# A change to a kernel

A Trainium2 kernel in Tile. Each change is traced through the code before it is run; then its result is given, and at the end why.

## The inputs

From the reference program:

~~~python
D_MODEL = 2048
BATCH = 1
SEQ = 256
DEPTH = 1
ATT_HEADS = 16
ATT_KV_HEADS = 2
HEAD_DIM = 64
ATT_WIDTH = ATT_HEADS * HEAD_DIM
KV_WIDTH = ATT_KV_HEADS * HEAD_DIM
GROUP = ATT_HEADS // ATT_KV_HEADS
WINDOW = 128
BLOCK = 128
ROT_DIM = HEAD_DIM // 4
ROPE_THETA = 500000.0
HG_HEADS = 8
HG_EXPAND = 128
HG_HEAD_V = 128
HG_F_WIDTH = HG_HEADS * HG_EXPAND
HG_V_WIDTH = HG_HEADS * HG_HEAD_V
CHUNK = 64
N_LB = DEPTH + 1
FFN_HIDDEN = ((8 * D_MODEL // 3 + 255) // 256) * 256
N_MOD = 6
IN_COLS = ATT_WIDTH + 2 * KV_WIDTH + 2 * HG_F_WIDTH + 2 * HG_V_WIDTH + 2 * D_MODEL
EPS = 1e-6
DEPTH_2 = 2
N_MIXERS = 2
GRID_W = 64
N_META = 16
NORM_EPS = 1e-6
ATTN_HEADS = 16
ATTN_KV_HEADS = 8
ATTN_GROUP = ATTN_HEADS // ATTN_KV_HEADS
ATTN_HEAD_DIM = 128
ATTN_WIDTH = ATTN_HEADS * ATTN_HEAD_DIM
ATTN_KV_WIDTH = ATTN_KV_HEADS * ATTN_HEAD_DIM
ATTN_IN = 2 * ATTN_WIDTH + 2 * ATTN_KV_WIDTH
Q_BLOCK = 128
ROPE_THETA_2 = 10000.0
ROPE_AXIS_DIM = ATTN_HEAD_DIM // 2
GLA_HEADS = 4
def setup_inputs(seed=0):
    out = dict(first_inputs(seed))
    for name, value in second_inputs(seed + 1).items():
        if name != "x":
            out[name + "_2"] = value
    return out
def setup_inputs(seed=0):
    import zlib
    import numpy as np
    out = dict(_drawn_inputs(seed))
    spreads = {}
    factors = {'hg_lower_bounds': 2.785,
     'attn_q_norm_2': 8.0,
     'attn_k_norm_2': 8.0,
     'gla_o_norm_2': 26.086,
     'post_norm_2': 2.746}
    for name, (base, spread) in spreads.items():
        noise = np.random.default_rng([zlib.crc32(name.encode()), seed]).standard_normal(out[name].shape)
        drawn = base * np.exp(spread * noise) if base else spread * noise
        out[name] = __import__('jax').numpy.asarray(drawn.astype(out[name].dtype))
    for name, factor in factors.items():
        out[name] = (out[name] * factor).astype(out[name].dtype)
    return out
~~~

## The kernel

This version passes the check below. Parts that the changes do not touch are left out, as marked.

~~~python
from contextlib import ExitStack
import concourse.bass as bass
import concourse.tile as tile
from concourse import mybir
from concourse._compat import with_exitstack
F32 = mybir.dt.float32
F32R = mybir.dt.float32r
I32 = mybir.dt.int32
U8 = mybir.dt.uint8
AF = mybir.ActivationFunctionType
ALU = mybir.AluOpType
AX = mybir.AxisListType
PSUM = bass.MemoryType.PSUM
D = 2048
S = 256
META = 16
T2 = S + META
KT = D // 128
# ... lines 19 to 37 stand in the diff
    _n += _w
NVEC = _n
_FCOLS = {}
_n = 0
for _name, _w in [("ident", 128), ("ones", 128), ("perm1", 128), ("perm2", 128), ("cos2", T2),
                  ("sin2", T2), ("invf", 1), ("esel", 15)]:
    _FCOLS[_name] = (_n, _w)
    _n += _w
NFC = _n
NUC = 8 * 128 + 64
def _tile_chunks(ap, nk):
# ... lines 49 to 56 stand in the diff
    for n in range(KT):
        plan += _tile_chunks(a["w_out"][n], KT)
    plan += [a["w_fwave"][k] for k in range(KT)]
    i = 0
    for gi, gn in enumerate(FGROUPS):
# ... lines 62 to 74 left out
def body(ctx, tc, a, out, dbg=None):
    nc = tc.nc
    ctx.enter_context(tc.manual_schedule())
    cst = ctx.enter_context(tc.tile_pool(name="cst", bufs=1))
    wraw = ctx.enter_context(tc.tile_pool(name="wraw", bufs=NRAW))
    whp = ctx.enter_context(tc.tile_pool(name="whp", bufs=NSPLIT))
    wlp = ctx.enter_context(tc.tile_pool(name="wlp", bufs=NSPLIT))
# ... lines 82 to 85 left out
    ps = ctx.enter_context(tc.tile_pool(name="ps", bufs=8, space=PSUM))
    def bank(name):
        return ps.tile([128, 512], F32, tag="b", name=name)
    def slot(name, dt=F32):
        return slp.tile([128, 4 * T2], dt, tag="s", name=name)
    def slot4(name, dt=F32):
        return slot(name, dt)[:, :4 * S].rearrange("p (a t) -> p a t", a=4)
    def tiles(name, n, T, dt=F32):
        sl = {}
        class Lazy:
            def __getitem__(self, i):
# ... lines 97 to 102 stand in the diff
    def t2(name="t2", n=2, T=S):
        return t2p.tile([128, 2 * T2], F32, tag="t", name=name)[:, :n * T].rearrange(
            "p (a t) -> p a t", a=n)
    def small(name, n):
        return sm.tile([128, n], F32, tag=name, name=name)
    tt = nc.vector.tensor_tensor
    stt = nc.vector.scalar_tensor_tensor
    ts = nc.vector.tensor_scalar
    act = nc.scalar.activation
# ... lines 112 to 128 stand in the diff
    def C(name, i=0, n=None):
        o, w = _FCOLS[name]
        n = w - i if n is None else n
        return fc[:, o + i:o + i + n]
    ident = C("ident")
    ones = C("ones")
    identr = cst.tile([128, 128], F32R, name="identr")
# ... lines 136 to 143 stand in the diff
    raws, splits = {}, {}
    ptr = dict(dma=0, hi=0, lo=0, use=0)
    def dma_chunks(upto):
        while ptr["dma"] < min(upto, len(plan)):
            i = ptr["dma"]
            n = plan[i].shape[1]
            raws[i] = wraw.tile([128, CW], F32, tag="raw", name="raw")
            nc.sync.dma_start(out=raws[i][:, :n], in_=plan[i])
            ptr["dma"] += 1
    def split_hi(upto):
        while ptr["hi"] < min(upto, len(plan)):
# ... lines 155 to 157 left out
            wh = whp.tile([128, CW], F32R, tag="wh", name="wh")
# ... lines 159 to 161 left out
    def split_lo(upto):
        while ptr["lo"] < min(upto, len(plan)):
# ... lines 164 to 166 left out
            wl = wlp.tile([128, CW], F32R, tag="wl", name="wl")
# ... lines 168 to 171 left out
    def next_chunk():
        i = ptr["use"]
        ptr["use"] += 1
        split_lo(i + 1)
        split_hi(i + NSPLIT)
        return splits.pop(i)
    def later_chunks():
        i = ptr["use"]
        split_lo(i + NSPLIT - 1)
        dma_chunks(i + NSPLIT + 1)
    def mm3(o, wh, wl, xh, xl, first, last, skip=False):
        kw = dict(skip_group_check=True) if skip else {}
        nc.tensor.matmul(o, lhsT=wh, rhs=xh, start=first, stop=False, **kw)
# ... lines 185 to 192 stand in the diff
        try:
            return next(item[1])
# ... lines 195 to 210 stand in the diff
    def run(nk, hi, lo, T, evac, n):
        acc = bank("acc")
        kc = nk if nk <= 8 else nk // 2
        for k0 in range(0, nk, kc):
            wh, wl = next_chunk()
            for kk in range(kc):
                ks = slice(kk * 128, (kk + 1) * 128)
# ... lines 218 to 220 left out
            budget = kc * T * 3 / 2400.0 - kc * 128 / 960.0 - 0.07
# ... lines 222 to 224 left out
    def rsqrt(v, r, t):
        ts(out=t.bitcast(I32), in0=v.bitcast(I32), scalar1=1, scalar2=None,
           op0=ALU.arith_shift_right)
        ts(out=r.bitcast(I32), in0=t.bitcast(I32), scalar1=-1, scalar2=0x5F3759DF,
           op0=ALU.mult, op1=ALU.add)
        for _ in range(3):
            stt(out=t, in0=r, scalar=-0.5, in1=v, op0=ALU.mult, op1=ALU.mult)
            tt(out=t, in0=t, in1=r, op=ALU.mult)
            stt(out=r, in0=t, scalar=1.5, in1=r, op0=ALU.add, op1=ALU.mult)
# ... lines 234 to 237 left out
        ts(out=v[:, :nf], in0=src[:, :nf], scalar1=1.0 / width, scalar2=1e-6, op0=ALU.mult,
           op1=ALU.add)
# ... lines 240 to 243 left out
    def rstd_rows(acc, T, width):
        bl = blocks(T)
        n = len(bl)
        st = bank("st")
        v, r, w = small("rv", 4), small("rr", 4), small("rw", 4)
        for i, (o, m) in enumerate(bl):
            nc.tensor.matmul(st[:m, i:i + 1], lhsT=acc[:, o:o + m], rhs=ones[:, 0:1], start=True,
                             stop=True)
        if T % 128:
            nc.vector.memset(v, 1.0)
        mean_eps(v, st, T, 1, width)
        rsqrt(v[:, :n], r[:, :n], w[:, :n])
        dg = t2("dg", 3, 128)
        for i, (o, m) in enumerate(bl):
            ts(out=dg[:m, i, :m], in0=ident[:m, :m], scalar1=r[:m, i:i + 1], scalar2=None,
               op0=ALU.mult)
        yield 1.3
        rb = bank("rb")
        for i, (o, m) in enumerate(bl):
            nc.tensor.matmul(rb[:, o:o + m], lhsT=ones[:m, :], rhs=dg[:m, i, :m], start=True,
                             stop=True)
        return rb
    def now(gen):
        while True:
            try:
                next(gen)
            except StopIteration as e:
                return e.value
    def rstd_heads(ss, nh, T, back=True):
# ... lines 273 to 295 left out
    def pair(hi, lo, t, scale=None):
# ... lines 297 to 301 left out
        pair_lo(hi, lo, t, scale)
        yield 0.34
    def pair_lo(hi, lo, t, scale=None):
        if scale is None:
            tt(out=lo, in0=t, in1=hi.bitcast(F32), op=ALU.subtract)
# ... lines 307 to 460 stand in the diff
        ang, trn = t1("ang"), t1("trn")
        posi = t1("posi").bitcast(I32)
        nc.scalar.dma_start(out=posi, in_=a["pos"].partition_broadcast(128))
        yield 0.0
        nc.vector.tensor_copy(ang, posi)
        ts(out=ang, in0=ang, scalar1=C("invf"), scalar2=None, op0=ALU.mult)
        ts(out=trn, in0=ang, scalar1=0.15915494309189535, scalar2=12582912.0, op0=ALU.mult,
           op1=ALU.add)
        ts(out=trn, in0=trn, scalar1=12582912.0, scalar2=None, op0=ALU.subtract)
        yield 0.8
        for part in (6.25, 0.033203125, -1.7817820413520692e-05):
            stt(out=ang, in0=trn, scalar=-part, in1=ang, op0=ALU.mult, op1=ALU.add)
        ts(out=ang, in0=ang, scalar1=3.1415925, scalar2=-3.1415925, op0=ALU.min, op1=ALU.max)
# ... lines 474 to 479 stand in the diff
        run(KT, H1[0], H1[1], S, evac, n)
# ... lines 481 to 486 stand in the diff
            ts(out=Pg[:, i], in0=Pg[:, i], scalar1=lbt[:, 4, n:n + 1], scalar2=lbt[:, 3, n:n + 1],
               op0=ALU.mult, op1=ALU.add)
        key = slot4("key")
        S0 = slot("S0")[:, :1024].rearrange("p (h b t) -> p h b t", h=4, b=2)
# ... lines 491 to 496 left out
        def scores(lhs, rhs):
            out_ = []
            for pr in range(2):
                sb = bank("hgs")
                for i in range(4):
                    hd, b = pr * 2 + i // 2, i % 2
                    sl = slice(b * 128, (b + 1) * 128)
# ... lines 504 to 514 left out
        for lev in range(8):
# ... lines 516 to 537 left out
            if lev:
                tt(out=Rv[:, :, 0, :], in0=Rv[:, :, 0, :], in1=kv[:, :, 0, :], op=ALU.mult)
# ... lines 540 to 545 stand in the diff
                             rhs=Rt[:, i, 128:256], start=True, stop=True)
# ... lines 547 to 553 stand in the diff
                hd = pr * 2 + i
                o = ob[:, i * S:(i + 1) * S]
                vt = vtok[g][:, hd]
                nc.tensor.matmul(o[:, 0:128], lhsT=vt[:, 0], rhs=S0[:, hd, 0], start=True,
                                 stop=True)
                nc.tensor.matmul(o[:, 128:256], lhsT=vt[:, 0], rhs=SX[:, hd], start=True,
                                 stop=False)
# ... lines 561 to 567 stand in the diff
        ss = bank("hgq")
        for i in range(4):
            nc.tensor.matmul(ss[:4, :S], lhsT=C("esel", 7 - i, 4), rhs=sq[:, i], start=(i == 0),
                             stop=(i == 3))
        hr = yield from rstd_heads(ss, 4, S)
        for i in range(4):
            rb = bank("hrb")
            nc.tensor.matmul(rb[:, :S], lhsT=ident[:4, i:i + 1].to_broadcast([4, 128]), rhs=hr,
                             start=True, stop=True)
# ... lines 577 to 582 stand in the diff
            yield 0.0
# ... lines 584 to 615 stand in the diff
        for tb in range(2):
            w = 128 * (tb + 1)
            sc = bank("asc")
            m = maskr[:, 256 - w:].unsqueeze(1).to_broadcast([128, 2, w])
            nc.tensor.matmul(sc[:, :2 * w].rearrange("p (i w) -> p i w", i=2), lhsT=identr, rhs=m,
# ... lines 621 to 634 left out
        ts(out=mx[:, :, :, 2], in0=mx[:, :, :, 1], scalar1=-1.0, scalar2=None, op0=ALU.mult)
# ... lines 636 to 638 left out
        for tb in range(2):
            sv = two("s", tb)
            for i in range(2):
# ... lines 642 to 647 stand in the diff
        yield 0.3
        for tb in range(2):
# ... lines 650 to 653 left out
        for tb in range(2):
            w = 128 * (tb + 1)
            tp = bank("atp")
# ... lines 657 to 677 left out
        for i in range(2):
            pair_lo(oah[jq * 2 + i][p0], oal[jq * 2 + i][p0], ob[p0, i * S:(i + 1) * S])
        att["live"] -= 1
        yield 0.7
    def evac_gh(n, p):
# ... lines 683 to 701 stand in the diff
    gat = tiles("gat", 2 * KT, S)
    def evac_gate(n, p):
        act(out=gat[n], in_=p, func=AF.Tanh, scale=0.5)
    def proj(n):
        y2 = []
        for oph, opl in ((oah, oal), (ohh, ohl)):
            wh, wl = next_chunk()
            yb = bank("yp")
            for k in range(8):
                ks = slice(k * 128, (k + 1) * 128)
# ... lines 712 to 714 left out
            if len(y2) == 1:
                ta = t1()
                stt(out=ta, in0=gat[2 * n], scalar=1.0, in1=y2[0], op0=ALU.add, op1=ALU.mult)
                bg_step(1.0)
            else:
                tb = t1()
                stt(out=tb, in0=gat[2 * n + 1], scalar=1.0, in1=y2[1], op0=ALU.add, op1=ALU.mult)
# ... lines 722 to 734 stand in the diff
    dump("ohh", ohh[3].bitcast(F32))
    dump("mgh", hh[3][:, :S].bitcast(F32))
    def add_sq(acc, sq, n):
# ... lines 738 to 742 left out
    def evac_y(y, acc, T):
        def evac(n, p):
            nc.scalar.copy(y[n], p)
            sq = t1("sq", T)
# ... lines 747 to 752 left out
        tt(out=t, in0=rb[:, :T], in1=y[k], op=ALU.mult)
        stt(out=x[k][:, t0:], in0=t, scalar=col, in1=x[k][:, t0:], op0=ALU.mult, op1=ALU.add)
    def next_layer(y, yacc, Ty, ycol, Tx, xcol, G, T, evac):
        rb = now(rstd_rows(yacc, Ty, D))
        st = bank("xst")
        accs = [bank("wave") for _ in range(G)]
# ... lines 759 to 766 left out
        for k in range(KT):
# ... lines 768 to 770 left out
            wh, wl = next_chunk()
            for g in range(G):
                ks = slice(g * 128, (g + 1) * 128)
# ... lines 774 to 779 left out
        ts(out=v, in0=st[:, :Tx], scalar1=1.0 / D, scalar2=1e-6, op0=ALU.mult, op1=ALU.add)
        rsqrt(v, r2[:, :Tx], w)
        for g in range(G):
            evac(g, accs[g][:, :T])
    finish("pair")
    y, yacc = tiles("y", KT, S), t1("yacc")
    for n in range(KT):
        run(KT, H1[0], H1[1], S, evac_y(y, yacc, S), n)
    ada_finish(2 * KT)
    st_["rate"] = 0.1
    spawn(shift_columns(), "y")
    finish("y")
    ffc = cst.tile([128, 88], F32, name="ffc")
    ffs = {}
# ... lines 794 to 799 left out
        tt(out=t, in0=p[:, :S], in1=r2[:, :S], op=ALU.mult)
# ... lines 801 to 806 left out
        stt(out=m, in0=t, scalar=cc, in1=m, op0=ALU.add, op1=ALU.mult)
# ... lines 808 to 810 left out
        while j not in ffs:
            yield 0.0
        stt(out=t, in0=t, scalar=cc, in1=ffs.pop(j), op0=ALU.add, op1=ALU.mult)
# ... lines 814 to 827 left out
    def y2_sq(n):
        sq = t1("sq")
# ... lines 830 to 832 left out
    for gi, gn in enumerate(FGROUPS):
        zz["h"], zz["l"] = tiles("zh", gn, S, F32R), tiles("zl", gn, S, F32R)
        n0 = 0
        if gi == 0:
            next_layer(y, yacc, S, lambda k: gcol[:, 1, k:k + 1], S,
                       lambda k: gcol[:, 2, k:k + 1], GF, TF, evac_ff)
            dump("x1", x[5])
            n0 = GF
        for n in range(n0, 2 * gn):
            run(KT, H2[0], H2[1], TF, evac_ff, n)
        finish("ff")
        zh, zl = zz["h"], zz["l"]
        for n in range(KT):
            run(gn, lambda k: zh[k], lambda k: zl[k], S, evac_part(gi), n)
    ada_finish()
    finish("y")
    T = T2
# ... lines 850 to 858 left out
        tt(out=t, in0=p, in1=r2[:, r], op=ALU.mult)
        return t
    def rope2(t, dst):
# ... lines 862 to 864 left out
        tt(out=u, in0=pq[:, :T], in1=C("sin2"), op=ALU.mult)
        tt(out=t, in0=t, in1=C("cos2"), op=ALU.mult)
        tt(out=dst, in0=t, in1=u, op=ALU.add)
    def key_head(n, t):
        sq = t1("sq", T)
        act(out=sq, in_=t, func=AF.Square)
# ... lines 871 to 876 stand in the diff
        rope2(t, kk2[n])
        yield 1.05
# ... lines 879 to 884 stand in the diff
                             start=True, stop=True)
            tt(out=kk2[i], in0=rb[:, :T], in1=kk2[i], op=ALU.mult)
# ... lines 887 to 901 left out
    def query_head(n, t):
        sq = t1("sq", T)
# ... lines 904 to 911 left out
        r = yield from rstd_heads(ss, 1, T, back=False)
# ... lines 913 to 918 stand in the diff
            sc = bank("sc2")
            nc.tensor.matmul(sc[:m, :T], lhsT=q[:, o:o + m], rhs=kk2[j], start=True, stop=True)
            scs.append(sc)
        for b, (o, m) in enumerate(tbs):
# ... lines 923 to 928 left out
        for b, (o, m) in enumerate(tbs):
            pe = t1("pe", T)
# ... lines 931 to 936 stand in the diff
        for b, (o, m) in enumerate(tbs):
            ts(out=pts[b][:m], in0=pts[b][:m], scalar1=mx[:m, b, 3:4], scalar2=None, op0=ALU.mult)
        yield 0.9
        pt = slot("pt")[:, :3 * T].rearrange("p (b t) -> p b t", b=3)
        for sb, (so, sn) in enumerate(tbs):
            tp = bank("tp2")
# ... lines 943 to 967 left out
        stt(out=t, in0=t, scalar=1.0, in1=g, op0=ALU.add, op1=ALU.mult)
        yield 0.35
        while n not in oo:
            yield 0.0
        tt(out=t, in0=t, in1=oo.pop(n), op=ALU.mult)
# ... lines 973 to 1020 left out
        stt(out=fl(N), in0=fl(N), scalar=0.0, in1=fl(E), op0=ALU.min, op1=ALU.subtract)
# ... lines 1022 to 1025 left out
    def gla_scores(hd):
        while hd not in Ns:
# ... lines 1028 to 1046 left out
        tt(out=N[:, 2:4, R], in0=graw, in1=N[:, 2:4, R], op=ALU.subtract)
# ... lines 1048 to 1050 left out
        tt(out=Qi.rearrange("p a (n c) -> p a n c", c=64), in0=Nc,
           in1=Nc[:, :, :, 31:32].to_broadcast([128, 4, 4, 64]), op=ALU.subtract)
        yield 1.1
        act(out=Ki, in_=Qi, func=AF.Exp, scale=-1.0 / 16)
        act(out=Qi, in_=Qi, func=AF.Exp, scale=1.0 / 16)
        yield 0.0
        for d in range(2):
            sl = slice(2 * d, 2 * d + 2)
# ... lines 1059 to 1064 stand in the diff
            blk, hf = ch // 2, ch % 2
            rows = slice(64 * hf, 64 * hf + 64)
            cs = slice(ch * 64, ch * 64 + 64)
            c0 = blk * S + blk * 128 + 64 * hf
# ... lines 1069 to 1075 left out
        for h in (64, 128):
# ... lines 1077 to 1079 left out
            tl = tot[:, :, 0:nb]
            tt(out=tl, in0=gv[:, :, :, 0, h - 1], in1=v[:, 2:4, :, 0, h - 1], op=ALU.subtract)
            tl = tl.unsqueeze(3).to_broadcast([128, 2, nb, h])
# ... lines 1083 to 1117 left out
        tt(out=km, in0=N[:, 0:2, 15:16].to_broadcast([128, 2, 16]), in1=N[:, 0:2, 0:16],
           op=ALU.subtract)
# ... lines 1120 to 1123 left out
        tt(out=km, in0=km, in1=kx[:, :, 0:16], op=ALU.mult)
        tt(out=qm, in0=qm, in1=q, op=ALU.mult)
# ... lines 1126 to 1134 left out
        for hf in range(2):
            rows = slice(64 * hf, 64 * hf + 64)
            for blk in range(2):
                c0 = blk * 128 + 64 * hf
# ... lines 1139 to 1144 stand in the diff
            vbs[hd] = (slot("vAB")[:, :1024].rearrange("p (a d) -> p a d", a=2),
                       t2("vM", 4, 128)[:16].rearrange("p a t -> p (a t)"))
        vb, vM = vbs[hd]
        cs = slice(n * 128, (n + 1) * 128)
# ... lines 1149 to 1155 left out
    def gla_out(hd):
        while hd not in SSs:
# ... lines 1158 to 1160 left out
        acc = t1("oacc")
# ... lines 1162 to 1172 left out
        rb = yield from rstd_rows(acc, S, 512)
# ... lines 1174 to 1179 left out
        tt(out=lr, in0=p, in1=r2, op=ALU.mult)
# ... lines 1181 to 1211 left out
        stt(out=t, in0=t, scalar=1.0, in1=g, op0=ALU.add, op1=ALU.mult)
# ... lines 1213 to 1215 left out
        tt(out=t, in0=t, in1=gouts[n // 4][:, n % 4], op=ALU.mult)
# ... lines 1217 to 1237 left out
    rb = now(rstd_rows(yacc, S, D))
# ... lines 1239 to 1241 left out
def _pack(np, w, cols):
    K = w.shape[0]
    kt = K // 128
    v = w.reshape(kt, 128, w.shape[1])
    out = np.zeros((len(cols), 128, kt, 128), w.dtype)
    for i, c in enumerate(cols):
        for dst, src, n in c:
            out[i, :, :, dst:dst + n] = v[:, :, src:src + n].transpose(1, 0, 2)
    return out.reshape(len(cols), 128, kt * 128)
# ... lines 1251 to 1255 left out
    return [[(0, start + i * 128, 128)] for i in range(n)]
def _layout(inp):
# ... lines 1258 to 1279 stand in the diff
    wf = f["w_ffn_in"][0]
    cols = [t for p in zip(_full(0, 44), _full(HID, 44)) for t in p]
    a["w_fwave"] = _wave(np, wf, cols[:GF])
    a["w_ffn_in"] = _pack(np, wf, cols[GF:])
    k0 = 0
# ... lines 1285 to 1287 left out
    cols = _full(2048, 8) + _full(3072, 8)
# ... lines 1289 to 1296 left out
    cols = [[(0, 6144, 16), (32, 6160, 16)]]
    for h in range(5):
        if h < 4:
            cols += _full(h * 256, 2) + _full(1024 + h * 256, 2) + _full(2048 + h * 512, 4)
        if h >= 1:
            cols += _full(4096 + (h - 1) * 512, 4)
    a["gla_wave"] = _wave(np, f["gla_w_in_2"][0], cols[:G2])
    a["gla_w_in"] = _pack(np, f["gla_w_in_2"][0], cols[G2:])
# ... lines 1305 to 1311 stand in the diff
                 qn=col(f["attn_q_norm_2"][0]), kn=col(f["attn_k_norm_2"][0]),
                 gkb=col(f["gla_gk_bias_2"][0]), gon=col(f["gla_o_norm_2"][0]),
                 sink=np.broadcast_to(f["attn_sinks"][0], (128, 16)))
    a["vec"] = np.concatenate([parts[n] for n in _VCOLS], axis=1)
# ... lines 1316 to 1351 left out
        same = (sidx // (2 * h)) == (tidx // (2 * h))
# ... lines 1353 to 1371 left out
~~~

## The check

Each version is built for the chip and then run in the instruction-level simulator with its race detector on. The run must end, and the outputs must be finite and agree with the reference within bounds. A version can fail by a data race, a semaphore race, a deadlock, NaN or inf, wrong values, a read of memory that it has not written, or a refusal by the build. The simulator fills memory that was never written with NaN and refuses most reads of bytes that still belong to an earlier tile. Tile gives a tile its slot at its first write; tiles of one tag take their slots in the order in which the code first writes them, while other ready work may be reordered; a deadlock over slots is found when the kernel is built.

## Change 1, to the kernel above

~~~diff
--- before.py
+++ after.py
@@ -19,19 +19,21 @@
 HID = 5632
 FGROUPS = [16, 16, 12]
 CW = 1024
-NWAVE = 14
+KG = [2, 2, 4, 4, 4]
+G1 = 28
 GF = 6
 G2 = 6
 TF = S + 2
 LAG2 = 2
-NSLOT = 18
+NSLOT = 22
 NT1 = 13
 NT2 = 4
 NRAW = 5
+NHOLD = 5
 NSPLIT = 3
 _VCOLS = {}
 _n = 0
-for _name, _w in [("bada", 96), ("gpm", 16), ("gqm", 16), ("gpf", 16), ("gqf", 16),
+for _name, _w in [("c", 16), ("bada", 96), ("gpm", 16), ("gqm", 16), ("gpf", 16), ("gqf", 16),
                   ("hglb", 16), ("hgn", 1), ("pre", 32), ("post", 32), ("qn", 1), ("kn", 1),
                   ("gkb", 16), ("gon", 4), ("sink", 16)]:
     _VCOLS[_name] = (_n, _w)
@@ -49,8 +51,8 @@
     kc = nk if nk <= 8 else nk // 2
     return [ap[:, k0 * 128:(k0 + kc) * 128] for k0 in range(0, nk, kc)]
 def _plan(a):
-    plan = [a["w_wave"][k, h] for k in range(KT) for h in range(2)]
-    for i in range(60):
+    plan = [a["w_first"][i] for i in range(a["w_first"].shape[0])]
+    for i in range(74 - G1):
         plan += _tile_chunks(a["w_in"][i], KT)
     for n in range(KT):
         plan += _tile_chunks(a["w_proj"][n], KT)
@@ -97,6 +99,9 @@
                 if i // 4 not in sl:
                     sl[i // 4] = slot(f"{name}{i // 4}", dt)
                 return sl[i // 4][:, (i % 4) * T:(i % 4 + 1) * T]
+            def two(self, i):
+                return sl[i // 4][:, (i % 4) * T:(i % 4 + 2) * T].rearrange(
+                    "p (a t) -> p a t", a=2)
         return Lazy()
     def t1(name="t1", T=S):
         return t1p.tile([128, T2], F32, tag="t", name=name)[:, :T]
@@ -112,17 +117,17 @@
     def dump(name, ap):
         if dbg and name in dbg:
             nc.sync.dma_start(out=dbg[name], in_=ap)
-    cb = [slot("cb")[:, :CW] for _ in range(2)]
-    for i in range(2):
-        nc.sync.dma_start(out=cb[i], in_=a["c"][i * CW:(i + 1) * CW].partition_broadcast(128))
     vec = cst.tile([128, NVEC], F32, name="vec")
     fc = cst.tile([128, NFC], F32, name="fc")
     uc = cst.tile([128, NUC], U8, name="uc")
     nc.scalar.dma_start(out=vec, in_=a["vec"])
-    x = [cst.tile([128, T2], F32, name=f"x{k}") for k in range(KT)]
-    for k in range(KT):
-        nc.scalar.dma_start(out=x[k], in_=a["xt"][k])
     nc.scalar.dma_start(out=fc, in_=a["fc"])
+    def load_x():
+        xs = [slot("x") for _ in range(KT // 4)]
+        for i, t in enumerate(xs):
+            nc.sync.dma_start(out=t, in_=a["xt"][i])
+        return [xs[k // 4][:, (k % 4) * T2:(k % 4 + 1) * T2] for k in range(KT)]
+    x = load_x()
     def V(name, i=0, n=1):
         o, w = _VCOLS[name]
         return vec[:, o + i:o + i + n]
@@ -136,8 +141,7 @@
     maskr = cst.tile([128, 2 * 128], F32R, name="maskr")
     hh = [cst.tile([128, T2], F32R, name=f"hh{k}") for k in range(KT)]
     hl = [cst.tile([128, T2], F32R, name=f"hl{k}") for k in range(KT)]
-    mod2 = cst.tile([128, 96, 2], F32, name="mod2")
-    mod = cst.tile([128, 6, KT], F32, name="mod")
+    mod = cst.tile([128, 6 * KT], F32, name="mod")
     gcol = cst.tile([128, 4, KT], F32, name="gcol")
     r2 = cst.tile([128, T2], F32, name="r2")
     plan = _plan(a)
@@ -185,8 +189,7 @@
         nc.tensor.matmul(o, lhsT=wh, rhs=xl, start=False, stop=False, **kw)
         nc.tensor.matmul(o, lhsT=wl, rhs=xh, start=False, stop=last, **kw)
     bg = []
-    st_ = dict(credit=0.0, quota=0.0, rate=0.55)
-    ada_todo = []
+    st_ = dict(credit=0.0, quota=0.0, rate=0.0)
     def spawn(gen, name=None):
         bg.append((name, gen))
     def advance(item):
@@ -195,16 +198,27 @@
         except StopIteration:
             bg.remove(item)
             return 0.0
-    def bg_step(budget, width=5):
+    def bg_step(budget, width=14):
         st_["credit"] = min(st_["credit"] + budget, 2.5)
         for item in list(bg)[:width]:
             if st_["credit"] <= 0:
                 break
             st_["credit"] -= advance(item)
         st_["quota"] = min(st_["quota"] + st_["rate"], 4.0)
-        if st_["quota"] >= 1.0 and (st_["credit"] > 0.0 or st_["quota"] >= 2.0):
+        if st_["quota"] >= 1.0:
             st_["quota"] -= 1.0
-            st_["credit"] -= ada_step()
+            ada_step()
+    done = set()
+    def until(*keys):
+        while any(k not in done for k in keys):
+            yield 0.0
+    held = dict(n=0, most=NHOLD)
+    def acquire(n):
+        while held["n"] + n > held["most"]:
+            yield 0.0
+        held["n"] += n
+    def release(n):
+        held["n"] -= n
     def finish(*names):
         while any(n in names for n, _ in bg):
             bg_step(2.0, 8)
@@ -307,154 +321,150 @@
         else:
             stt(out=lo, in0=t, scalar=scale, in1=hi.bitcast(F32), op0=ALU.mult, op1=ALU.subtract)
     ada_raw = []
-    ada_done = []
-    def ada_load(take):
-        if not ada_todo:
-            return
-        s, j, half = ada_todo.pop(0)
-        raw = take()
-        nc.sync.dma_start(out=raw, in_=a["w_ada"][s * KT + j, :, half * CW:(half + 1) * CW])
-        ada_raw.append((s, j, half, raw))
+    ada_todo = []
+    def modv(s, j, n=1):
+        return mod[:, s * KT + j:s * KT + j + n]
+    def unit_first(j0, g):
+        def view(t):
+            return t[:, :2 * KT].rearrange("p (s j) -> p s j", s=2)[:, :, j0:j0 + g].rearrange(
+                "p s (b q) -> p s b q", b=2)
+        return dict(w=g * 64, view=view, tv="p (q s b r) -> p s b q r", td=dict(s=2, b=2, r=32),
+                    src=lambda k: a["w_ada"][k][:, 0:2, j0 * 128:(j0 + g) * 128],
+                    raw=lambda t: t[:, :g * 256].rearrange("p (s d) -> p s d", s=2),
+                    cols=[(0, "gpm", 1, j0, g, 1.0)])
+    def unit_half(s, h):
+        def view(t):
+            o = s * KT + h * 8
+            return t[:, o:o + 8].rearrange("p (i q) -> p i q", i=4)
+        g = {2: (1, "gqm", 0.0), 4: (2, "gpf", 1.0), 5: (3, "gqf", 0.0)}.get(s)
+        return dict(w=256, view=view, tv="p (q i r) -> p i q r", td=dict(i=4, r=32),
+                    src=lambda k: a["w_ada"][k][:, s, h * 1024:(h + 1) * 1024],
+                    raw=lambda t: t,
+                    cols=[(g[0], g[1], s, h * 8, 8, g[2])] if g else [])
     def ada_take():
         return wraw.tile([128, CW], F32, tag="raw", name="araw")
+    def ada_load(take=ada_take):
+        if ada_todo:
+            u, k = ada_todo.pop(0)
+            raw = take()
+            nc.sync.dma_start(out=u["raw"](raw), in_=u["src"](k))
+            ada_raw.append((u, k, raw))
     def ada_use():
-        s, j, half, raw = ada_raw.pop(0)
-        i = s * KT + j
-        stt(out=raw, in0=raw, scalar=1.0, in1=cb[half], op0=ALU.mult, op1=ALU.mult,
-            accum_out=mod2[:, i, half:half + 1])
-        if half == 0:
-            return
-        m = mod[:, s, j:j + 1]
-        stt(out=m, in0=mod2[:, i, 0:1], scalar=mod2[:, i, 1:2], in1=V("bada", i), op0=ALU.add,
-            op1=ALU.add)
-        g = {1: (0, "gpm"), 2: (1, "gqm"), 4: (2, "gpf"), 5: (3, "gqf")}.get(s)
-        if g is not None:
-            stt(out=gcol[:, g[0], j:j + 1], in0=m, scalar=0.0 if s in (2, 5) else 1.0,
-                in1=V(g[1], j), op0=ALU.add, op1=ALU.mult)
+        u, k, raw = ada_raw.pop(0)
+        w = u["w"]
+        if k == 0:
+            u["bank"] = bank("ada")
+        for i in range(4):
+            nc.tensor.matmul(u["bank"][32 * i:32 * i + 32, :w],
+                             lhsT=V("c", k).to_broadcast([128, 32]),
+                             rhs=raw[:, i * w:(i + 1) * w], start=(k == 0), stop=(k == KT - 1),
+                             skip_group_check=True)
+        return u if k == KT - 1 else None
+    def ada_columns(u):
+        w = u["w"]
+        row = t1("row")
+        nc.scalar.copy(row[:, :w], u["bank"][:, :w])
+        yield 0.0
+        tp = bank("adat")
+        for q in range(w // 128):
+            qs = slice(q * 128, (q + 1) * 128)
+            nc.tensor.transpose(tp[:, qs], row[:, qs], ident)
+        tv = tp[:, :w].rearrange(u["tv"], **u["td"])
+        tv = tv[:, :, :, :, 0] if len(u["td"]) == 3 else tv[:, :, :, 0]
+        bada = vec[:, _VCOLS["bada"][0]:_VCOLS["bada"][0] + 96]
+        tt(out=u["view"](mod), in0=tv, in1=u["view"](bada), op=ALU.add)
+        for gi, name, s, j0, n, one in u["cols"]:
+            stt(out=gcol[:, gi, j0:j0 + n], in0=modv(s, j0, n), scalar=one, in1=V(name, j0, n),
+                op0=ALU.add, op1=ALU.mult)
+        yield 0.3
     def ada_step():
-        if not ada_raw:
-            ada_load(ada_take)
-            return 0.0
-        ada_use()
-        ada_load(ada_take)
-        return 1.3
+        if ada_raw:
+            u = ada_use()
+            if u:
+                spawn(ada_columns(u), "ada")
+        ada_load()
     def ada_finish(left=0):
         while len(ada_todo) + len(ada_raw) > left:
             ada_step()
+        finish("ada")
     def shift_columns():
         for j in range(KT):
-            nc.scalar.copy(hh[j][:, S:TF], mod[:, 3, j:j + 1].to_broadcast([128, 2]))
+            nc.scalar.copy(hh[j][:, S:TF], modv(3, j).to_broadcast([128, 2]))
         yield 0.0
         for j in range(KT):
-            tt(out=hl[j][:, S:TF], in0=mod[:, 3, j:j + 1].to_broadcast([128, 2]),
+            tt(out=hl[j][:, S:TF], in0=modv(3, j).to_broadcast([128, 2]),
                in1=hh[j][:, S:TF].bitcast(F32), op=ALU.subtract)
             if j % 4 == 3:
                 yield 0.3
     R = slice(META, T2)
     P = [slot4(f"P{g}") for g in range(2)]
     qh = [slot4(f"qh{g}") for g in range(2)]
-    vtok = [slot(f"vtok{g}")[:, :1024].rearrange("p (h b d) -> p h b d", h=4, b=2)
-            for g in range(2)]
-    def evac_f(n, p):
-        act(out=P[n // 4][:, n % 4], in_=p, func=AF.Sigmoid)
-    def evac_q(n, p):
-        t, q = t1(), qh[n // 4][:, n % 4]
-        act(out=t, in_=p, func=AF.Tanh, scale=0.5)
-        nc.scalar.copy(q, p)
-        spawn(silu2(q, t), "silu")
-    def silu2(q, t):
-        stt(out=q, in0=t, scalar=1.0, in1=q, op0=ALU.add, op1=ALU.mult)
-        yield 0.34
-    def to_tokens(t, dst):
+    ih = [slot4(f"ih{g}") for g in range(2)]
+    vtok = [None, None]
+    qr = tiles("qr", 8, S)
+    def to_tokens(t, dst, key=None):
         vt = bank("vt")
         for b in range(2):
             nc.tensor.transpose(vt[:, b * 128:(b + 1) * 128], t[:, b * 128:(b + 1) * 128], ident)
         nc.scalar.copy(dst, vt[:, :256].rearrange("p (b d) -> p b d", b=2))
-        yield 0.0
-    def evac_i(n, p):
-        t = t1()
-        nc.scalar.copy(t, p)
-        spawn(to_tokens(t, vtok[n // 4][:, n % 4]), "tok")
-    ssq = t1("ssq")
-    for k in range(KT):
-        sq = t1()
-        act(out=sq, in_=x[k][:, R], func=AF.Square)
-        if k == 0:
-            nc.vector.tensor_copy(ssq, sq)
-        else:
-            tt(out=ssq, in0=ssq, in1=sq, op=ALU.add)
-    rb = now(rstd_rows(ssq, S, D))
-    rbs = t1("rbs")
-    nc.scalar.copy(rbs, rb[:, :S])
-    accs = [bank("wave") for _ in range(NWAVE // 2)]
-    wacc = [accs[n // 2][:, (n % 2) * S:(n % 2 + 1) * S] for n in range(NWAVE)]
-    ada_todo += [(s, j, h) for j in range(KT) for s in (1, 0) for h in range(2)]
-    take = lambda: slot("araw")[:, :CW]
-    for _ in range(4):
-        ada_load(take)
-    dma_chunks(2)
-    for _ in range(4):
-        ada_load(take)
-    hfs = {}
-    def first_h(k):
-        for _ in range(4):
-            ada_use()
-        hf = hfs[k] = t1("hf")
-        ts(out=hf, in0=xns.pop(k), scalar1=gcol[:, 0, k:k + 1], scalar2=mod[:, 0, k:k + 1],
-           op0=ALU.mult, op1=ALU.add)
-        nc.scalar.copy(hh[k][:, :S], hf)
-    def first_x(k):
-        xns[k] = t1("xn")
-        nc.gpsimd.tensor_tensor(out=xns[k], in0=x[k][:, R], in1=rbs, op=ALU.mult)
-    xns = {}
-    first_x(0)
-    first_h(0)
-    for k in range(KT):
-        if k + 1 < KT:
-            first_x(k + 1)
-        pair_lo(hh[k][:, :S], hl[k][:, :S], hfs.pop(k))
-        for half in range(2):
-            wh, wl = next_chunk()
-            nw = NWAVE // 2
-            for i in range(nw):
-                n = half * nw + i
-                ks = slice(i * 128, (i + 1) * 128)
-                mm3(wacc[n], wh[:, ks], wl[:, ks], hh[k][:, :S], hl[k][:, :S],
-                    k == 0 and n % 2 == 0, k == KT - 1, skip=True)
-            dma_chunks(ptr["use"] + 2)
-            for _ in range(2):
-                ada_load(take)
-        if k + 1 < KT:
-            first_h(k + 1)
-    for n in range(NWAVE):
-        kind, i = (evac_f, evac_q, evac_i)[n // 4] if n < 12 else evac_f, n % 4
-        kind(i if n < 12 else 4 + i, wacc[n])
-    ada_todo += [(s, j, h) for s in (2, 3, 4, 5) for j in range(KT) for h in range(2)]
-    for i in range(0, NUC, 256):
-        n = min(256, NUC - i)
+        done.add(key)
+        yield 0.0
+    def first_place(n):
+        if n >= 24:
+            n -= 24
+            return pair_of(qr, n), aq_pair(n)
+        g, i = n // 12, n % 4
+        kind = n % 12 // 4
+        t = (P, qh, ih)[kind][g][:, i:i + 2]
+        return t, (f_pair, q_pair, i_pair)[kind](g, i, t)
+    def pair_of(tl, n):
+        tl[n]
+        return tl.two(n)
+    def f_pair(g, i, t):
+        act(out=t, in_=t, func=AF.Sigmoid)
+        done.add(("f", g, i))
+        yield 0.0
+    def q_pair(g, i, t):
+        th = t2("th")
+        act(out=th, in_=t, func=AF.Tanh, scale=0.5)
+        yield 0.0
+        stt(out=t, in0=th, scalar=1.0, in1=t, op0=ALU.add, op1=ALU.mult)
+        done.add(("q", g, i))
+        yield 0.6
+    def i_pair(g, i, t):
+        if i == 0:
+            vtok[g] = slot(f"vtok{g}")[:, :1024].rearrange("p (h b d) -> p h b d", h=4, b=2)
+        yield from to_tokens(t[:, 0], vtok[g][:, i], None)
+        yield from to_tokens(t[:, 1], vtok[g][:, i + 1], ("i", g, i))
+    def aq_pair(n):
+        yield from rope1(n, qr[n], qr[n])
+        yield from rope1(n + 1, qr[n + 1], qr[n + 1])
+    hgn2 = cst.tile([128, 1], F32, name="hgn2")
+    gon2 = cst.tile([128, 4], F32, name="gon2")
+    hpi = cst.tile([128, 1], F32, name="hpi")
+    lbt = cst.tile([128, 5, 8], F32, name="lbt")
+    def later_constants():
+        for i in range(0, NUC, 256):
+            n = min(256, NUC - i)
+            t = t1("mask")
+            nc.scalar.dma_start(out=t[:, :n], in_=a["uc"][:, i:i + n])
+            nc.gpsimd.tensor_copy(uc[:, i:i + n], t[:, :n])
         t = t1("mask")
-        nc.scalar.dma_start(out=t[:, :n], in_=a["uc"][:, i:i + n])
-        nc.gpsimd.tensor_copy(uc[:, i:i + n], t[:, :n])
-    t = t1("mask")
-    nc.scalar.dma_start(out=t, in_=a["amask"])
-    nc.scalar.copy(maskr, t)
-    nc.scalar.copy(identr, ident)
-    hgn2 = cst.tile([128, 1], F32, name="hgn2")
-    ts(out=hgn2, in0=V("hgn"), scalar1=0.5, scalar2=None, op0=ALU.mult)
-    gon2 = cst.tile([128, 4], F32, name="gon2")
-    ts(out=gon2, in0=V("gon", 0, 4), scalar1=0.5, scalar2=None, op0=ALU.mult)
-    hpi = cst.tile([128, 1], F32, name="hpi")
-    nc.vector.memset(hpi, 1.5707963267948966)
-    lbt = cst.tile([128, 5, 8], F32, name="lbt")
-    a0, a1 = V("hglb", 0, 8), V("hglb", 8, 8)
-    tt(out=lbt[:, 0], in0=a0, in1=a1, op=ALU.max)
-    tt(out=lbt[:, 1], in0=a0, in1=lbt[:, 0], op=ALU.subtract)
-    tt(out=lbt[:, 2], in0=a1, in1=lbt[:, 0], op=ALU.subtract)
-    act(out=lbt[:, 1:3], in_=lbt[:, 1:3], func=AF.Exp)
-    tt(out=lbt[:, 3], in0=lbt[:, 1], in1=lbt[:, 2], op=ALU.add)
-    nc.vector.reciprocal(out=lbt[:, 3], in_=lbt[:, 3])
-    tt(out=lbt[:, 3], in0=lbt[:, 3], in1=lbt[:, 1], op=ALU.mult)
-    ts(out=lbt[:, 4], in0=lbt[:, 3], scalar1=-1.0, scalar2=1.0, op0=ALU.mult, op1=ALU.add)
+        nc.scalar.dma_start(out=t, in_=a["amask"])
+        nc.scalar.copy(maskr, t)
+        nc.scalar.copy(identr, ident)
+        ts(out=hgn2, in0=V("hgn"), scalar1=0.5, scalar2=None, op0=ALU.mult)
+        ts(out=gon2, in0=V("gon", 0, 4), scalar1=0.5, scalar2=None, op0=ALU.mult)
+        nc.vector.memset(hpi, 1.5707963267948966)
+        a0, a1 = V("hglb", 0, 8), V("hglb", 8, 8)
+        tt(out=lbt[:, 0], in0=a0, in1=a1, op=ALU.max)
+        tt(out=lbt[:, 1], in0=a0, in1=lbt[:, 0], op=ALU.subtract)
+        tt(out=lbt[:, 2], in0=a1, in1=lbt[:, 0], op=ALU.subtract)
+        act(out=lbt[:, 1:3], in_=lbt[:, 1:3], func=AF.Exp)
+        tt(out=lbt[:, 3], in0=lbt[:, 1], in1=lbt[:, 2], op=ALU.add)
+        nc.vector.reciprocal(out=lbt[:, 3], in_=lbt[:, 3])
+        tt(out=lbt[:, 3], in0=lbt[:, 3], in1=lbt[:, 1], op=ALU.mult)
+        ts(out=lbt[:, 4], in0=lbt[:, 3], scalar1=-1.0, scalar2=1.0, op0=ALU.mult, op1=ALU.add)
     akv = slot4("akv")
     kr, vat, cos1, sin1 = (akv[:, i] for i in range(4))
     def angles():
@@ -474,6 +484,7 @@
         stt(out=trn, in0=ang, scalar=-1.0, in1=ang, op0=ALU.mult, op1=ALU.max)
         act(out=sin1, in_=ang, func=AF.Sin)
         act(out=cos1, in_=trn, func=AF.Sin, scale=-1.0, bias=hpi)
+        done.add("angles")
         yield 1.6
     H1 = (lambda k: hh[k][:, :S]), (lambda k: hl[k][:, :S])
     def win(evac, n):
@@ -481,6 +492,10 @@
     ohh, ohl = tiles("ohh", 8, S, F32R), tiles("ohl", 8, S, F32R)
     oah, oal = tiles("oah", 8, S, F32R), tiles("oal", 8, S, F32R)
     def hgrn(g):
+        if g:
+            yield from until(("hgrn", g - 1))
+        yield from until(*[(kind, g, i) for kind in "fqi" for i in (0, 2)])
+        yield from acquire(2)
         Pg, q = P[g], qh[g]
         for i in range(4):
             n = g * 4 + i
@@ -540,6 +555,7 @@
             if lev < 7:
                 tt(out=Pv[:, :, 1, :], in0=Pv[:, :, 1, :], in1=last, op=ALU.add)
             yield 1.8
+        release(2)
         sb = bank("hgx")
         for i in range(4):
             nc.tensor.matmul(sb[:, i * 128:(i + 1) * 128], lhsT=Rt[:, i, 0:128],
@@ -547,7 +563,7 @@
         SX = key.rearrange("p a t -> p (a t)")[:, :512].rearrange("p (h t) -> p h t", h=4)
         nc.scalar.copy(SX, sb.rearrange("p (h t) -> p h t", h=4))
         yield 0.0
-        o_ = slot4("oh")
+        o_ = Pg
         for pr in range(2):
             ob = bank("oh")
             for i in range(2):
@@ -561,7 +577,7 @@
                 nc.tensor.matmul(o[:, 128:256], lhsT=vt[:, 1], rhs=S0[:, hd, 1], start=False,
                                  stop=True)
             nc.scalar.mul(o_[:, pr * 2:pr * 2 + 2], ob.rearrange("p (h t) -> p h t", h=2), 0.5)
-        sq = slot4("osq")
+        sq = slot4("R")
         act(out=sq, in_=o_, func=AF.Square)
         dump(f"oh{g}", o_)
         yield 0.0
@@ -577,6 +593,7 @@
             tt(out=o_[:, i], in0=rb[:, :S], in1=o_[:, i], op=ALU.mult)
             yield 0.34
         ohs[g] = o_
+        done.add(("hgrn", g))
     ohs = {}
     def hg_gate(hd, t):
         while hd // 4 not in ohs:
@@ -584,32 +601,35 @@
         stt(out=t, in0=t, scalar=1.0, in1=ohs[hd // 4][:, hd % 4], op0=ALU.add, op1=ALU.mult)
         yield 0.34
         yield from pair(ohh[hd], ohl[hd], t, hgn2)
-    qr = tiles("qr", 8, S)
-    def rope1(t, dst):
+    def rope1(n, t, dst):
+        yield from until("angles")
         pq = bank("pq")
         nc.tensor.matmul(pq[:, :S], lhsT=C("perm1"), rhs=t, start=True, stop=True)
         u = t1()
         tt(out=u, in0=pq[:, :S], in1=sin1, op=ALU.mult)
         tt(out=t, in0=t, in1=cos1, op=ALU.mult)
         tt(out=dst, in0=t, in1=u, op=ALU.add)
+        done.add(("rope", n))
         yield 1.0
     def evac_rope1(n, p):
         t = t1()
         nc.scalar.copy(t, p)
-        spawn(rope1(t, qr[n] if n < 8 else kr), "rope")
+        spawn(rope1(n, t, qr[n] if n < 8 else kr), "rope")
     def evac_av(n, p):
         t = t1()
         nc.scalar.copy(t, p)
-        spawn(to_tokens(t, vat.rearrange("p (b d) -> p b d", b=2)), "rope")
+        spawn(to_tokens(t, vat.rearrange("p (b d) -> p b d", b=2), "vat"), "rope")
     att = dict(live=0)
     def two(name, tb):
         if tb:
             return t2(name, 2, 256)
         return t1(name).rearrange("p (a t) -> p a t", a=2)
     def attend1(g, jq):
+        yield from until("vat", ("rope", 8), ("rope", 2 * jq), ("rope", 2 * jq + 1))
         while att["live"] >= 2:
             yield 0.0
         att["live"] += 1
+        yield from acquire(2)
         p0 = slice(64 * g, 64 * g + 64)
         sk = V("sink", g * 8 + jq * 2, 2)
         scs = []
@@ -642,6 +662,7 @@
                 act(out=sv[:, i], in_=scs[tb][:, i], func=AF.Exp, scale=0.125,
                     bias=mx[:, tb, i, 2:3], accum_out=mx[:, tb, i, 4:5])
             pr.append(sv)
+        release(2)
         yield 0.0
         tt(out=mx[:, :, :, 4], in0=mx[:, :, :, 4], in1=mx[:, :, :, 3], op=ALU.add)
         nc.vector.reciprocal(out=mx[:, :, :, 5], in_=mx[:, :, :, 4])
@@ -683,19 +704,98 @@
         t = t1("gh")
         act(out=t, in_=p, func=AF.Tanh, scale=0.5)
         spawn(hg_gate(n, t), "hg")
-    for n in (6, 7):
-        win(evac_f, n)
-    spawn(hgrn(0), "hg")
-    spawn(angles(), "ang")
-    for n in range(4, 8):
-        win(evac_q, n)
-    for n in range(4, 8):
-        win(evac_i, n)
+    st = bank("st")
+    for k in range(KT):
+        sq = t1()
+        act(out=sq, in_=x[k][:, R], func=AF.Square)
+        nc.tensor.matmul(st[:, :S], lhsT=ones, rhs=sq, start=(k == 0), stop=(k == KT - 1))
+    rbs, v, w = t1("rbs"), t1("rv"), t1("rw")
+    ts(out=v, in0=st[:, :S], scalar1=1.0 / D, scalar2=1e-6, op0=ALU.mult, op1=ALU.add)
+    rsqrt(v, rbs, w)
+    units = [unit_first(sum(KG[:i]), g) for i, g in enumerate(KG)]
+    ada_todo += [(u, k) for u in units for k in range(KT)]
+    take = lambda: slot("araw")[:, :CW]
+    def first_h(k):
+        hf = hfs[k] = t1("hf")
+        stt(out=hf, in0=x[k][:, R], scalar=gcol[:, 0, k:k + 1], in1=rbs, op0=ALU.mult,
+            op1=ALU.mult)
+        act(out=hh[k][:, :S], in_=hf, func=AF.Identity, bias=modv(0, k))
+    def first_lo(k):
+        stt(out=hl[k][:, :S], in0=hfs.pop(k), scalar=modv(0, k), in1=hh[k][:, :S].bitcast(F32),
+            op0=ALU.add, op1=ALU.subtract)
+    hfs = {}
+    for _ in range(6):
+        ada_load(take)
+    for k in range(KT):
+        u = ada_use()
+        if k < KT - 6:
+            ada_load(take)
+        else:
+            dma_chunks(min(k - KT + 7, 4))
+    now(ada_columns(u))
+    for _ in range(4):
+        ada_load(take)
+    for k in range(KG[0]):
+        first_h(k)
+    for k in range(KG[0]):
+        first_lo(k)
+    k0 = 0
+    for gi, g in enumerate(KG):
+        m = 8 // g
+        nch = G1 // m
+        steps, fin = 0, None
+        last = gi == len(KG) - 1
+        for c in range(nch):
+            wh, wl = next_chunk()
+            banks = []
+            for i in range(m):
+                if i % 2 == 0:
+                    banks.append(bank("acc"))
+                o = banks[-1][:, i % 2 * S:(i % 2 + 1) * S]
+                for kk in range(g):
+                    ks = slice((i * g + kk) * 128, (i * g + kk + 1) * 128)
+                    mm3(o, wh[:, ks], wl[:, ks], hh[k0 + kk][:, :S], hl[k0 + kk][:, :S],
+                        kk == 0 and i % 2 == 0, kk == g - 1, skip=True)
+            if c == nch - 2 and not last:
+                next(fin)
+                for k in range(k0 + g, k0 + g + KG[gi + 1]):
+                    first_h(k)
+            if c == nch - 1 and not last:
+                for k in range(k0 + g, k0 + g + KG[gi + 1]):
+                    first_lo(k)
+            later_chunks()
+            for i, p in enumerate(banks):
+                dst, then = first_place(c * m + i * 2)
+                p = p.rearrange("p (a t) -> p a t", a=2)
+                if gi == 0:
+                    nc.scalar.copy(dst, p)
+                else:
+                    tt(out=dst, in0=p, in1=dst, op=ALU.add)
+                if last:
+                    spawn(then, "first")
+            while not last and steps < min(KT, -(-KT * (c + 1) // (nch - 2))):
+                u = ada_use()
+                ada_load(take)
+                steps += 1
+                if u:
+                    fin = ada_columns(u)
+                    next(fin)
+            if last:
+                bg_step(0.8)
+                if c == 0:
+                    spawn(angles(), "ang")
+                if c == 6:
+                    spawn(hgrn(0), "hg")
+            if gi == 2 and c == 0:
+                later_constants()
+        k0 += g
+    units = [unit_half(s, h) for s in (2, 4, 3, 5) for h in range(2)]
+    ada_todo += [(u, k) for u in units for k in range(KT)]
+    st_["rate"] = 0.65
     spawn(hgrn(1), "hg")
-    for n in range(9):
+    for n in range(G1 - 24, 9):
         win(evac_rope1, n)
     win(evac_av, 0)
-    finish("rope")
     for g in range(2):
         for jq in range(4):
             spawn(attend1(g, jq), "att")
@@ -722,13 +822,16 @@
                 tt(out=ta, in0=ta, in1=tb, op=ALU.add)
                 spawn(pair(H1[0](n), H1[1](n), ta, 0.5), "pair")
                 bg_step(0.7)
-    for n in range(24):
+    for n in range(28):
         win(evac_gate, n)
     for n in range(8):
+        while n // 4 not in ohs:
+            bg_step(2.0)
         win(evac_gh, n)
-    for n in range(24, 32):
+    for n in range(28, 32):
         win(evac_gate, n)
-    finish("hg", "att")
+    finish("hg", "att", "rope")
+    x[:] = load_x()
     for n in range(KT):
         proj(n)
     dump("oah", oah[3].bitcast(F32))
@@ -871,6 +974,7 @@
         nc.scalar.mul(t, t, V("kn"))
         yield 0.0
         if n == 0:
+            yield from acquire(1)
             ssb["k"] = bank("kss")
         nc.tensor.matmul(ssb["k"][:8, :T], lhsT=C("esel", 7 - n, 8), rhs=sq, start=(n == 0),
                          stop=(n == 7))
@@ -879,6 +983,7 @@
         if n < 7:
             return
         kr_ = yield from rstd_heads(ssb["k"], 8, T)
+        release(1)
         for i in range(8):
             rb = bank("krb")
             nc.tensor.matmul(rb[:, :T], lhsT=ident[:8, i:i + 1].to_broadcast([8, 128]), rhs=kr_,
@@ -913,6 +1018,7 @@
         rq = small("rq", 3)
         ts(out=rq, in0=r[:, :3], scalar1=SC2, scalar2=None, op0=ALU.mult)
         j, i = n // 2, n % 2
+        yield from acquire(3)
         scs = []
         mx = small("mx2", 12).rearrange("p (b c) -> p b c", b=3)
         for b, (o, m) in enumerate(tbs):
@@ -931,6 +1037,7 @@
             act(out=pe[:m], in_=scs[b][:m, :T], func=AF.Exp, scale=rq[:m, b:b + 1],
                 bias=mx[:m, b, 1:2], accum_out=mx[:m, b, 2:3])
             pts.append(pe)
+        release(3)
         yield 0.0
         for b, (o, m) in enumerate(tbs):
             nc.vector.reciprocal(out=mx[:m, b, 3:4], in_=mx[:m, b, 2:3])
@@ -1059,6 +1166,7 @@
             tt(out=Qi[:, sl], in0=Qi[:, sl], in1=q, op=ALU.mult)
             tt(out=Ki[:, sl], in0=Ki[:, sl], in1=kx[:, :, R], op=ALU.mult)
             yield 1.2
+        yield from acquire(2)
         main = bank("gm")
         bk = bank("gb")
         for ch in range(4):
@@ -1139,6 +1247,7 @@
                 nc.vector.copy_predicated(SS[rows, blk, c0:c0 + 64],
                                           uc[rows, 1024:1088], bk[rows, blk * 64:blk * 64 + 64])
         SSs[hd] = SS
+        release(2)
         yield 0.6
     def gla_value(hd, n, t):
         if n == 0:
@@ -1258,22 +1367,27 @@
     import numpy as np
     f = {k: np.asarray(v) for k, v in inp.items()}
     a = {}
-    a["xt"] = np.concatenate([f["meta_tokens_2"], f["x"][0]], axis=0).T.reshape(KT, 128, T2)
+    a["xt"] = np.concatenate([f["meta_tokens_2"], f["x"][0]], axis=0).T.reshape(
+        KT // 4, 4, 128, T2).transpose(0, 2, 1, 3).reshape(KT // 4, 128, 4 * T2)
     a["pos"] = f["positions"][0]
-    a["c"] = f["c"][0]
-    a["w_ada"] = f["w_ada"][0].T.reshape(96, 128, D)
+    a["w_ada"] = f["w_ada"][0].reshape(KT, 128, 6, D)
     w = f["w_in"][0]
     qa = [[(0, j * 64, 64), (64, (j + 8) * 64, 64)] for j in range(8)]
     ka, va = _full(1024, 1), _full(1152, 1)
     q_h, f_h, i_h, g_h = (_full(1280 + i * 1024, 8) for i in range(4))
     ga, gb = _full(5376, 16), _full(5376 + D, 16)
     gab = [t for p in zip(ga, gb) for t in p]
-    order = (f_h[:4] + q_h[:4] + i_h[:4] + f_h[4:] + q_h[4:] + i_h[4:] + qa + ka + va + gab[:24]
-             + g_h + gab[24:])
-    nw = NWAVE // 2
-    a["w_wave"] = _pack(np, w, order[:NWAVE]).reshape(2, nw, 128, KT, 128).transpose(
-        3, 0, 2, 1, 4).reshape(KT, 2, 128, nw * 128)
-    a["w_in"] = _pack(np, w, order[NWAVE:])
+    order = (f_h[:4] + q_h[:4] + i_h[:4] + f_h[4:] + q_h[4:] + i_h[4:] + qa + ka + va + gab[:28]
+             + g_h + gab[28:])
+    first = _pack(np, w, order[:G1])
+    parts, k0 = [], 0
+    for g in KG:
+        m = 8 // g
+        parts.append(first[:, :, k0 * 128:(k0 + g) * 128].reshape(
+            G1 // m, m, 128, g * 128).transpose(0, 2, 1, 3).reshape(G1 // m, 128, CW))
+        k0 += g
+    a["w_first"] = np.concatenate(parts, axis=0)
+    a["w_in"] = _pack(np, w, order[G1:])
     wp = f["w_attn_proj"][0].reshape(2, 8, 64, D).transpose(1, 0, 2, 3).reshape(1024, D)
     a["w_proj"] = _pack(np, np.concatenate([wp, f["w_hgrn_proj"][0]], axis=0), _full(0, 16))
     a["w_out"] = _pack(np, f["w_out"][0], _full(0, 16))
@@ -1305,7 +1419,7 @@
     a["gla_w_out"] = _pack(np, f["gla_w_out_2"][0], _full(0, 16))
     a["gk_up"] = f["gla_gk_up_2"][0]
     col = lambda t: np.asarray(t).reshape(-1, 128).T
-    parts = dict(bada=col(f["b_ada"][0]), gpm=col(f["g_pre_mix"][0]),
+    parts = dict(c=col(f["c"][0]), bada=col(f["b_ada"][0]), gpm=col(f["g_pre_mix"][0]),
                  gqm=col(f["g_post_mix"][0]), gpf=col(f["g_pre_ffn"][0]),
                  gqf=col(f["g_post_ffn"][0]), hglb=col(f["hg_lower_bounds"]),
                  hgn=col(f["hg_norm"][0]), pre=col(f["pre_norm_2"]), post=col(f["post_norm_2"]),
~~~

### Trace

1. The hunks, in order.
 - Constants: `KG`, `G1`, `NSLOT` 18→22, `NHOLD`, and `c` inside `vec`.
 - `_plan` reads `w_first`, then 46 tiles of `w_in`. `two(i)` is added.
 - `cb`, resident `x` and `mod2` go. `load_x()` uses four slots of tag `s`. `mod` becomes flat.
 - `bg_step` gets width 14. `until`, `acquire` and `release` are added.
 - The modulation moves from the vector engine to TensorE: `u["bank"] = bank("ada")`, 16 steps per unit, then `ada_columns`.
 - First projection: pairs accumulate in SBUF over five K groups.
 - `hgrn`, `rope1`, `attend1`, `key_head`, `query_head` and the GLA scores get keys and holds.
 - Gate order 28/4, and a second `load_x()`.
 - Packing changes to match.

2. Is the weight order consistent? `order` is 24 hgrn tiles, 8 `qa`, `ka`, `va`, 28 gates, 8 `g_h`, 4 gates, so 74. The first 28 end after four `qa`. The code then runs `range(G1 - 24, 9)`, which is n=4..8, then `evac_av`, 28 gates, 8 gh and 4 gates, so 46. It agrees.

3. Do the modulation columns land correctly? With g=2, w=128, and quarter i of `raw` is (s, b) = (i//2, i%2). The matmul writes partitions 32i..32i+31. The transpose puts column q*128+i*32+r, and `"p (q s b r) -> p s b q r"` reads r=0. With g=4, w=256 and q takes 2 values, j=j0+2b+q. `unit_half` gives column s*16+8h+2i+q. All match.
 The four matmuls share a bank but use separate quadrants. The Trainium skill's PSUM page says `first_mm` clears only the quadrants written, so the four `start=(k == 0)` do not disturb each other.

4. Are the steps enough for `next(fin)`? For gi=0, nch=7, and the step targets are 4, 7, 10, 13, 16 at c=0..4. So `fin` exists before c=5. For gi=2, nch=14, 16 is reached at c=11, before c=12. Loads total 80 = 5×16, and all are consumed by the end of gi=3. It closes.

5. Are the SBUF accumulators written before they are read? At gi=0 `nc.scalar.copy(dst, p)` writes every pair: m=4 gives n=4c and 4c+2, up to 26. Later groups add. `pair_of` does `tl[n]` before `tl.two(n)`, so the slot exists. `hpi`, `lbt`, `uc` and `maskr` are written at gi=2, before `angles` and `hgrn` in gi=4.
 In place, `rope1` reads `t` by matmul before rewriting it.

6. Space and slots. Four more slots are 4×4352 = 17408 bytes. Removing `x` frees 16×1088 = 17408, and `mod2` goes as well, so nothing grows materially. At the second `load_x`, `gat` has 8 slots and `ohh`, `ohl`, `oah`, `oal` have 8, with 4 for `x`: 20 of 22. Earlier slot tiles are finished by `finish("hg", "att", "rope")`.

7. PSUM banks: eight of tag `b`. The added "ada" bank is open from a unit's k=0 until `ada_columns` copies it, after k=15. Who else can hold banks over that span? `acquire` limits only generators, to 5. The straight-line `next_layer` does not call it.

8. Count inside `next_layer`: `rb = now(rstd_rows(yacc, Ty, D))` returns a bank. `st = bank("xst")` is read only after the k loop, by `ts(out=v, in0=st[:, :Tx], ...)`. `accs = [bank("wave") for _ in range(G)]` with GF=6 is evacuated only after that. `tt(out=t, in0=rb[:, :T], in1=y[k], op=ALU.mult)` reads `rb` per k. That is 1+1+6 = 8, every bank. The earlier code had no modulation bank, so eight sufficed.

9. Can an "ada" bank be open when `next_layer` starts? Units are s=2,4,3,5 with two halves each, 128 steps. `ada_finish(2 * KT)` stops when 32 remain in `ada_todo` plus `ada_raw`, so exactly the s=5 units if fewer than 96 have run. At that point one raw is already loaded, since `ada_step` loads after each use. The 96th use spawned `ada_columns`, and `finish("ada")` follows.

10. `finish` loops `bg_step(2.0, 8)`. `ada_columns` has two yields, so it needs three advances. `st_["rate"]` is still 0.65, because `st_["rate"] = 0.1` comes after `ada_finish`. Three passes add 1.95 to the quota, so at least one reaches 1.0, and the new condition no longer looks at credit. `ada_step()` then calls `ada_use()` for the first s=5 unit at k=0, which does `u["bank"] = bank("ada")` and a matmul. At most two or three such steps run, not 16. The unit stays open.

11. What if more than 96 steps had run before? Roughly 92 chunk steps in the gate phase, the `proj` calls and 32 in the y phase at 0.65 give about that count. Then `ada_finish` does nothing, and the count is inside an s=5 unit unless it falls exactly on a boundary of 16 with the column work done. Lines that call `bg_step` in `run` are left out, so the exact count is not fixed, but both cases leave a bank open except on that coincidence.

12. With it open, the ninth bank is wanted. The "ada" matmuls k≥1 and its copy are written after `next_layer`, where `run` resumes `bg_step`. The last "wave" tile's first write needs a slot. `rb`, `xst` and the five other waves are held until the loop ends, and the "ada" bank until instructions behind that loop on the same TensorE order. Does an unseen line copy `rb` to SBUF first? Lines 759 to 766 are left out; the printed read names `rb` as returned, so nothing printed frees it.

13. Remaining places: `acquire` counts are matched by releases (2 and 2, 1 and 1, 3 and 3). An `attend1` raises `live` before waiting, but the holders always advance, so that wait ends. The later `next_layer` comes after `ada_finish()` with nothing left, so no modulation bank is open there.

14. Forecast: no fault of values or of unwritten reads appears. The s=5 modulation bank opened by `finish("ada")` meets a `next_layer` that needs all eight banks; the build would find a cycle over PSUM slots. The residual doubt is the unseen part of `next_layer`.

Verdict before the run: it deadlocks (chance of passing: 27 in 100).

### Result

The version deadlocked.

~~~text
DeadlockException: Deadlock detected!
Tile xst_9428 (needed by I-9468, InstMatmult from kernel.py::879) is waiting for a slot of tag 'b' of pool 'ps' (bufs=8); all of that tag's slots are held by ada_9099, rb_9425, wave_9429, wave_9430, wave_9431, wave_9432, wave_9433, wave_9434.
Tile raw_9599 (needed by I-9600, InstDMACopy from kernel.py::155) is waiting for a slot of tag 'raw' (without tag= or offset=, a tile's tag is its name) of pool 'wraw' (bufs=5); all of that tag's slots are held by araw_9392, raw_9471, raw_9503, raw_9535, raw_9567.
Tile wh_9512 (needed by I-9513, InstTensorCopy from kernel.py::163) is waiting for a slot of tag 'wh' (without tag= or offset=, a tile's tag is its name) of pool 'whp' (bufs=3); all of that tag's slots are held by wh_9330, wh_9448, wh_9480.
If the tiles on a line above must be live at the same time, raise bufs= for their tag or give some of them another tag.
  line 1482, in kernel: with _tile.TileContext(nc) as tc:
~~~

## Trying a fix

Steps 7 to 12 found this: `ada_9099` is the open s=5 bank, `rb_9425` and six `wave` tiles hold the rest, so `xst_9428` gets none. The raw and wh lines queue behind it. The s=5 units must be closed before `next_layer`, whichever call opened them.

~~~diff
--- before.py
+++ after.py
@@ -889,5 +889,5 @@
     for n in range(KT):
         run(KT, H1[0], H1[1], S, evac_y(y, yacc, S), n)
-    ada_finish(2 * KT)
+    ada_finish()
     st_["rate"] = 0.1
     spawn(shift_columns(), "y")
~~~

With nothing left in `ada_todo` or `ada_raw`, neither `finish` nor `next_layer` can open a modulation bank, so rb, xst and six waves fit in eight. The burst leaves completed units unevacuated until `finish("ada")`; the two s=5 units hold two banks, plus transpose banks, which fits. `raw` holds one `araw` at a time there. The main doubt is a later deadlock or wrong value that this one hid. Chance of passing: 74 in 100.

The patched version passed the check.

The run passes with no modulation step left when `next_layer` starts, which bears out that the open unit was the fault; the patched version was not run on a chip. That `next_layer` needs no more than eight banks rests partly on lines of it that are left out, and the pass agrees with it. The patch cures the fault but gives up spreading the s=5 steps still queued over the code that follows, leaving the later `ada_finish()` nothing to do. "`raw` holds one `araw` at a time" is too strong: `ada_step` loads the next while the last's matmuls may still read.

## Why change 1 failed

A straight-line section that needs every slot of a tag must start with none held by work whose release has to wait for that section. That follows from `bufs=8` and the build's refusal. Before the change the same `ada_finish(2 * KT)` was harmless: the modulation was summed on the vector engine into `mod2`, and a step left in the queue held no PSUM bank.

On a chip. The build stops while the instructions are being ordered, so no program exists and nothing reaches a chip.

The trace in hindsight. The forecast of a deadlock over PSUM slots was right. Steps 7, 8 and 11 decided it. The holder list settles step 12's doubt: `rb` was still holding its slot.

Step 12 is false in "The last "wave" tile's first write needs a slot": all six waves held slots, and the tile that waited was `xst`. For the same reason its count of `xst` among the held banks is false. It is also false that the "ada" matmuls of k≥1 are all written after `next_layer`: `ada_step` uses one raw before it loads the next, so the step that loaded `araw_9392`, later than the one that opened `ada_9099` and ahead of `rb_9425`, had written one of k≥1.

Step 11's "Roughly 92 chunk steps" is an estimate resting on left-out `bg_step` lines. The result shows a unit open but not the exact count. The numbers in the tile names follow the order of the code, and `ada_9099` comes before `wh_9330`, which a chunk of the y phase made ahead of `ada_finish`. So the bank was opened before that call, in step 11's case of more than 96 steps, and not on the path of steps 9 and 10. Step 14 is false in "opened by `finish("ada")`".

The patched version passes with no step left to run at that point, which bears out that the open unit was the fault.

To carry over. When a change moves work into a PSUM accumulation that stays open across background steps, count its bank together with every bank held by straight-line code that starts while a unit can be part-way through.
